# A change to a kernel

A Trainium2 kernel in raw Bass. Each change is traced through the code before it is run; then its result is given, and at the end why.

## The inputs

From the reference program:

~~~python
D_MODEL = 1024
BATCH = 1
SEQ = 256
DEPTH = 1
N_HEADS = 8
HEAD_DIM = 64
ATTN_WIDTH = N_HEADS * HEAD_DIM
KV_RANK = 128
IDX_HEADS = 8
IDX_DIM = 64
TOPK_MAX = 256
Q_BLOCK = 128
CHUNK = 128
GMLP_GROUPS = 4
GMLP_GROUP_DIM = 128
GMLP_WIDTH = GMLP_GROUPS * GMLP_GROUP_DIM
NUM_BUCKETS = 32
MAX_DISTANCE = 128
N_GROUPS = 4
EXPERTS_PER_GROUP = 8
N_EXPERTS = N_GROUPS * EXPERTS_PER_GROUP
TOP_K_INNER = 2
D_FF_EXPERT = 256
EPS = 1e-6
IN_SIZES = (ATTN_WIDTH, KV_RANK, IDX_HEADS * IDX_DIM, IDX_DIM, IDX_HEADS, GMLP_WIDTH, GMLP_WIDTH, D_MODEL, D_MODEL)
IN_COLS = ATTN_WIDTH + KV_RANK + IDX_HEADS * IDX_DIM + IDX_DIM + IDX_HEADS + 2 * GMLP_WIDTH + 2 * D_MODEL
DEPTH_2 = 2
D_RG = D_MODEL
RG_HEADS = 8
RG_HEAD_DIM = D_RG // RG_HEADS
D_ML = D_MODEL
ML_HEADS = 4
ML_HEAD_DIM = D_ML // ML_HEADS
D_MIX = D_RG + D_ML
D_IN = 2 * D_RG + 3 * D_ML
CONV_WIDTH = 4
RG_C = 8.0
ML_CHUNK = 128
_drawn_inputs = setup_inputs
def setup_inputs(seed=0):
    out = dict(first_inputs(seed))
    for name, value in second_inputs(seed + 1).items():
        if name != "x":
            out[name + "_2"] = value
    return out
def setup_inputs(seed=0):
    import zlib
    import numpy as np
    out = dict(_drawn_inputs(seed))
    spreads = {}
    factors = {'kv_norm_g': 4.859,
     'ln_v_g': 8.0,
     'ln_v_b': 8.0,
     'b_spatial': 8.0,
     'norm2_g': 3.461,
     'router_group_b': 3.947,
     'router_expert_b': 3.647,
     'final_norm_g': 5.505,
     'norm_g_2': 8.0,
     'rg_conv_b_2': 6.334,
     'rg_w_a_2': 3.06,
     'rg_b_a_2': 8.0,
     'rg_b_x_2': 8.0,
     'ml_conv_b_2': 8.0,
     'ml_w_if_2': 8.0,
     'ml_norm_g_2': 8.0,
     'final_g_2': 2.854}
    for name, (base, spread) in spreads.items():
        noise = np.random.default_rng([zlib.crc32(name.encode()), seed]).standard_normal(out[name].shape)
        drawn = base * np.exp(spread * noise) if base else spread * noise
        out[name] = __import__('jax').numpy.asarray(drawn.astype(out[name].dtype))
    for name, factor in factors.items():
        out[name] = (out[name] * factor).astype(out[name].dtype)
    return out
~~~

## The kernel

This version passes the check below. Parts that the changes do not touch are left out, as marked.

~~~python
from contextlib import ExitStack
import numpy as np
import concourse.bass as bass
from concourse import mybir
F32 = mybir.dt.float32
ALU = mybir.AluOpType
ACT = mybir.ActivationFunctionType
AX = mybir.AxisListType
P = 128
T = 256
TT = T // P
D = 1024
KB = D // P
HEADS, HD = 8, 64
RANK = 128
TOPK = min(256, T // 4)
BUCKETS = 32
GROUPS, GDIM = 4, 128
EG, EPG = 4, 8
EXPERTS = EG * EPG
FF = 256
EPS = 1e-6
LAYERS = 2
MLH, MLD = 4, 256
TAPS = 4
PAD = TAPS - 1
XW = T + 4
VW = MLD + 1
CW = 256
RING = 6
BIG = 1e30
MASKED, TAKEN = -1e38, -3e38
SCALE = HD ** -0.5
IDX_SCALE = (8 ** -0.5) * (64 ** -0.5)
C_Q, C_CKV, C_QI, C_KI, C_WI, C_U, C_V, C_GA, C_GB = 0, 512, 640, 1152, 1216, 1224, 1736, 2248, 3272
V_NORM, V_ADA, V_RCW, V_MCW, V_RCB, V_BA, V_BX, V_LAM = 0, 8, 32, 64, 96, 104, 112, 120
LOG1P = [1.0 / k for k in (17, 15, 13, 11, 9, 7, 5, 3)]
class Banks:
    def __init__(self, banks, done, free):
        self.banks, self.done, self.free = banks, done, free
        self.put, self.got, self.names = 0, 0, {}
    def acquire(self, pe, name=None):
        n = self.put
        self.put += 1
        self.names[name] = n + 1
        if n >= len(self.banks):
            pe.wait_ge(self.free, n + 1 - len(self.banks))
        return self.banks[n % len(self.banks)]
    def take(self, eng):
        n = self.got
        self.got += 1
        eng.wait_ge(self.done, n + 1)
        return self.banks[n % len(self.banks)]
    def upto(self, name):
        return self.names[name]
class Chain:
    def __init__(self, eng, sem):
        self.eng, self.sem, self.count = eng, sem, {}
    def __call__(self, ins, sem=None):
        sem = sem or self.sem
        n = self.count.get(sem.name, 0) + 1
        self.count[sem.name] = n
        ins.then_inc(sem, 1)
        self.eng.wait_ge(sem, n)
def build(nc, a, out):
    with ExitStack() as ctx:
        def sb(name, shape):
            return ctx.enter_context(nc.sbuf_tensor(name, shape, F32))
        def sem(name):
            return ctx.enter_context(nc.semaphore(name))
        psum = [ctx.enter_context(nc.psum_tensor(f"bank{i}", [P, 512], F32)) for i in range(8)]
        ring = [sb(f"ring{i}", [P, KB * CW]) for i in range(RING)]
        x = sb("x", [P, TT, D])
        hT = sb("hT", [P, KB, T])
        tmp = sb("tmp", [P, 2048])
        rxp = sb("rxp", [P, KB * XW])
        mxp = sb("mxp", [P, KB * XW])
        s0, s1, s2, s3, s4 = (sb(f"s{i}", [P, MLH * 2 * VW]) for i in range(5))
        z0, z1, s5, s6, s7 = (sb(n, [P, 2048]) for n in ("z0", "z1", "s5", "s6", "s7"))
# ... lines 80 to 82 left out
        oth_t = sb("oth", [P, 2048])
# ... lines 84 to 90 left out
        colA = sb("colA", [P, 32])
# ... lines 92 to 95 left out
        small = sb("small", [P, 64])
# ... lines 97 to 109 left out
        comb = sb("comb", [P, TT, EXPERTS])
        rt = sb("rt", [P, 128])
        desc = sb("desc", [P, EPG])
        m8 = sb("m8", [P, 8])
        lneg, labs, lsp, ly, lt = (lam[:, i, :, :] for i in range(5))
        squares = s7[:, :].rearrange("p (t d) -> p t d", t=TT)
        xn = tmp[:, :].rearrange("p (t d) -> p t d", t=TT)
        qT = s0[:, 0:1024].rearrange("p (b t) -> p b t", b=4)
# ... lines 118 to 153 left out
        heT = s5[:, 0:1024].rearrange("p (e b t) -> p e b t", e=2, b=2)
        thg = s5[:, 1024:2048].rearrange("p (e n) -> p e n", e=2)
        sg = s6[:, 0:512]
        gfin = gateB
        rxv = rxp[:, :].rearrange("p (b t) -> p b t", b=KB)
        mxv = mxp[:, :].rearrange("p (b t) -> p b t", b=KB)
        def v8(s):
            return s[:, 0:2048].rearrange("p (b t) -> p b t", b=KB)
# ... lines 162 to 179 left out
        relscr = nc.dram_tensor("rel_scratch", (HEADS, 512), F32)
        relscr_ap = relscr.ap() if hasattr(relscr, "ap") else relscr
        diag = bass.AP(relscr_ap.tensor, 0, [[1, P], [512, HEADS], [1, T]])
        def bcast(ap, n):
            return bass.AP(ap.tensor, ap.offset, [[0, P], [1, n]])
        A = Banks(psum[0:4], sem("a_done"), sem("a_free"))
        B = Banks(psum[4:8], sem("b_done"), sem("b_free"))
        slot_full = [sem(f"slot_full{i}") for i in range(RING)]
        chunk_used = sem("chunk_used")
        s_act, s_dve, s_pool = sem("act_step"), sem("dve_step"), sem("pool_step")
        S = {n: sem(n) for n in (
# ... lines 191 to 196 left out
            "rg_root", "mconv_ready", "mtanh_ready", "mc_ready", "pads_ready", "lf_wanted", "lf_ready",
            "row_wanted", "row_ready", "kw_ready", "hh_ready", "hq_ready", "y_ready",
            "adab_loaded", "layer_done", "sp_wanted", "sp_ready", "csil_wanted", "csil_tanh", "hT_ready", "ln_loaded",
            "z_used", "rg_done", "oth_ready", "ckv_ready", "rstd_used", "hb_ready")}
        def cols_of(w, c, n=CW):
            return w[:, c:c + n].rearrange("(k p) c -> p k c", p=P)
        w_in = a["w_in"][0]
        chunks = []
        def add(*parts):
            chunks.append(parts)
        full = lambda t: t[:, :].rearrange("p (k c) -> p k c", k=KB)
        def colpart(lo, n):
            return lambda t: full(t)[:, :, lo:lo + n]
# ... lines 210 to 226 left out
        def addt(*parts):
            tail.append(parts)
# ... lines 229 to 247 left out
        E0 = NB1
        L0 = NB1 + 3 * EXPERTS
        block = ctx.enter_context(nc.Block())
        nparts = [len(c) for c in chunks] + [1] * (3 * EXPERTS) + [len(c) for c in tail]
        fill_value, filled = [], [0] * RING
# ... lines 253 to 257 left out
        def _(pe):
            state = {"n": 0, "free": 0}
            def chunk(k=None):
                n = state["n"]
                state["n"] += 1
                pe.wait_ge(slot_full[n % RING], fill_value[n])
                return ring[n % RING]
            def tr(dst, src, k=P):
                return pe.transpose(dst, src, ident[0:k, 0:k])
            def transpose_x(ready, tag):
                pe.wait_ge(S["xn_ready"], ready)
                for kb in range(KB):
                    b = B.acquire(pe, f"hT{tag}{kb}")
                    for tt in range(TT):
                        m = tr(b[:, tt * P:(tt + 1) * P], xn[:, tt, kb * P:(kb + 1) * P])
                    m.then_inc(B.done, 1)
            def projT(w, m, rhs, pool, name=None, nk=KB, k0=0):
                b = pool.acquire(pe, name)
                for kb in range(nk):
                    mm = pe.matmul(b[:, 0:T], w[:, (k0 + kb) * CW + m * P:(k0 + kb) * CW + (m + 1) * P], rhs[:, kb, :],
                                   start=(kb == 0), stop=(kb == nk - 1))
                mm.then_inc(pool.done, 1)
                return mm
            def used(pool=A, mm=None):
                if mm is None:
                    chunk_free.append((pool.done, pool.put))
                else:
                    state["free"] += 1
                    mm.then_inc(chunk_used, 1)
                    chunk_free.append((chunk_used, state["free"]))
# ... lines 288 to 366 left out
            def gate_job():
                if not gate_jobs:
                    return
                j, m = gate_jobs.pop(0)
                if m == 0:
                    gst["w"] = chunk()
                projT(gst["w"], m, hT, A, f"g{2 * j + m}")
                if m == 1:
                    used()
            for h in range(HEADS + 1):
                gate_job()
                if h < HEADS:
                    o = (h % 2) * 64
                    for tt in range(TT):
# ... lines 381 to 385 left out
                        pe.matmul(b[:, 0:ns], qT[o:o + 64, h // 2, tt * P:(tt + 1) * P], kvT[o:o + 64, h // 2, 0:ns],
                                  start=False, stop=True).then_inc(B.done, 1)
                gate_job()
                if h >= 1:
# ... lines 390 to 395 left out
                    tr(b[:, P:2 * P], pn[1][:, 0:P])
                    tr(b[:, 2 * P:3 * P], pn[1][:, P:2 * P]).then_inc(A.done, 1)
                    pe.wait_ge(A.free, A.upto(f"pT{g}"))
                    b = A.acquire(pe, f"o{g}")
# ... lines 400 to 437 left out
            NR = EG + EXPERTS
# ... lines 439 to 441 left out
                              start=(kb == 0), stop=False)
                mm = pe.matmul(b[:, tt * NR:(tt + 1) * NR], ones[0:1, :], rt_b[0:1, :], start=False, stop=True)
            mm.then_inc(B.done, 1)
            pe.wait_ge(B.free, B.upto("router"))
            pe.wait_ge(A.free, A.put)
            def gate_up(e, par, wg, wu):
                if not isinstance(e, int) or e >= 2:
                    pe.wait_ge(S["he_ready"], e - 1)
                for w, bank, done in ((wg, psum[par], S["gate_done"]), (wu, psum[2 + par], S["gu_done"])):
                    pe.wait_ge(slot_full[w[0]], w[1])
                    wt = ring[w[0]]
                    for m in range(2):
                        for kb in range(KB):
                            mm = pe.matmul(bank[:, m * T:(m + 1) * T], wt[:, kb * CW + m * P:kb * CW + (m + 1) * P],
                                           hT[:, kb, :], start=(kb == 0), stop=(kb == KB - 1))
                    mm.then_inc(done, 1)
            def down(e, par, wd):
                pe.wait_ge(S["he_ready"], e + 1)
                if not isinstance(e, int) or e >= 1:
                    pe.wait_ge(S["down_out"], e * 4)
                pe.wait_ge(slot_full[wd[0]], wd[1])
                wt = ring[wd[0]][:, :].rearrange("p (k c) -> p k c", k=2)
                for tt in range(TT):
                    for hf in range(2):
                        for k in range(2):
                            mm = pe.matmul(psum[4 + 2 * tt + hf][:, :], heT[:, par, k, tt * P:(tt + 1) * P],
                                           wt[:, k, hf * 512:(hf + 1) * 512], start=(k == 0), stop=(k == 1))
                        mm.then_inc(S["down_done"], 1)
            def at(n):
                return n % RING, fill_value[n]
            def at_i(n0, i):
                return n0 % RING, i * 16 + fill_value[n0]
            gate_up(0, 0, at(E0), at(E0 + 1))
            with pe.Fori(0, (EXPERTS - 2) // 2) as i:
                for j in range(2):
                    n0 = E0 + 2 + 3 * j
                    gate_up(i * 2 + (j + 1), (j + 1) % 2, at_i(n0, i), at_i(n0 + 1, i))
                    down(i * 2 + j, j, at_i(n0 + 2, i))
            n0 = E0 + 2 + 3 * (EXPERTS - 2)
            gate_up(EXPERTS - 1, 1, at(n0), at(n0 + 1))
            down(EXPERTS - 2, 0, at(n0 + 2))
            down(EXPERTS - 1, 1, at(n0 + 3))
            state["n"] = L0
            G, U, Dn = (lambda e: (S["gate_done"], e + 1)), (lambda e: (S["gu_done"], e + 1)), \
                (lambda e: (S["down_done"], 4 * e + 4))
# ... lines 487 to 490 left out
            assert len(chunk_free) == L0
            pe.wait_ge(S["down_out"], 4 * EXPERTS)
            for l in range(LAYERS):
                pe.wait_ge(S["csil_ready"], 1)
# ... lines 495 to 508 left out
                for j in range(4):
# ... lines 510 to 513 left out
                    pe.matmul(b[:, 0:CW], ones[0:1, :], adab[0:1, j * CW:(j + 1) * CW], start=False,
                              stop=True).then_inc(A.done, 1)
                    used()
                transpose_x(3 + l, f"L{l}")
# ... lines 518 to 524 left out
                for h in range(KB):
                    pe.wait_ge(S["conv_ready"], l * KB + h + 1)
                    b = A.acquire(pe, f"ri{l}{h}")
                    pe.matmul(b[:, 0:T], w[:, h, 0:P], rxc[:, h, :], start=True, stop=True)
                    pe.matmul(b[:, T:2 * T], w[:, h, P:2 * P], rxc[:, h, :], start=True, stop=True).then_inc(A.done, 1)
                used()
                for name in ("rz", "mx"):
# ... lines 532 to 538 left out
                def headT(w, src, name):
                    for h in range(MLH):
                        b = A.acquire(pe, f"{name}{l}{h}")
                        for m in range(2):
                            for k in range(2):
                                mm = pe.matmul(b[:, m * T:(m + 1) * T], w[:, 2 * h + k, m * P:(m + 1) * P],
                                               src(2 * h + k), start=(k == 0), stop=(k == 1))
                        mm.then_inc(A.done, 1)
# ... lines 547 to 661 left out
            def load(n, parts):
                if n >= RING:
                    sp.wait_ge(*chunk_free[n - RING])
                for dst, src in parts:
                    sp.dma_start(dst(ring[n % RING]), src).then_inc(slot_full[n % RING], 16)
            for n, parts in enumerate(chunks):
                load(n, parts)
            def expert_part(e, kind):
                k = 2 if kind == "w_down" else KB
                return (lambda t: t[:, :].rearrange("p (k c) -> p k c", k=k),
                        a[kind][0, e].rearrange("(k p) c -> p k c", p=P))
# ... lines 673 to 702 left out
        def _(act):
            step = Chain(act, s_act)
            f = act.activation
            def roots(n, view):
                act.wait_ge(S["root_wanted"], n)
                step(f(view, view, ACT.Sqrt), S["root_ready"])
            def sumsq():
                for tt in range(TT):
                    step(f(squares[:, tt, :], x[:, tt, :], ACT.Square, accum_out=small[:, tt:tt + 1]), S["ssq_ready"])
            def out_copy(dst, n, func=ACT.Copy, **k):
                b = A.take(act)
                step(f(dst, b[:, 0:n], func, **k), A.free)
            act.wait_ge(S["x_loaded"], 32)
            sumsq()
            roots(1, small[:, 2:4])
            act.wait_ge(B.free, B.upto("colA"))
            step(f(csil[:, :], colA[:, 17:25], ACT.Tanh, scale=0.5), S["csil_tanh"])
            for tt in range(TT):
# ... lines 721 to 751 left out
            def gate_job():
                if gates:
                    t, m = gates.pop(0)
                    out_copy(t[:, m, :], T, ACT.Tanh, scale=0.5)
# ... lines 756 to 783 left out
                        step(f(rt[:, 12:16], src, ACT.Exp, accum_out=rt[:, 7:8]), S["exp_ready"])
                    else:
                        step(f(rt[:, 24:32], src, ACT.Exp), S["exp_ready"])
            def gate_tanh(e, par):
                act.wait_ge(S["gu_done"], e + 1)
                if isinstance(e, int) and e < 2:
                    pass
                else:
                    act.wait_ge(S["he_ready"], e - 1)
                f(thg[:, par, :], psum[par][:, :], ACT.Tanh, scale=0.5).then_inc(S["tanh_gate"], 1)
            gate_tanh(0, 0)
            gate_tanh(1, 1)
            with act.Fori(1, EXPERTS // 2) as i:
                for j in range(2):
                    gate_tanh(i * 2 + j, j)
            act.wait_ge(S["down_out"], 4 * EXPERTS)
            sumsq()
            roots(5, small[:, 2:4])
# ... lines 802 to 825 left out
                def silu_part(dst, th_dst, name):
                    for m in range(KB):
                        b = A.take(act)
                        step(f(dst[:, m, :], b[:, 0:T], ACT.Copy))
                        step(f(th_dst[:, m, :], b[:, 0:T], ACT.Tanh, scale=0.5), A.free)
# ... lines 831 to 904 left out
        def _(v):
            step = Chain(v, s_dve)
            tsc, stt, tten = v.tensor_scalar, v.scalar_tensor_tensor, v.tensor_tensor
            roots_n = {"n": 0, "ssq": 0}
            def rstd(dst, src, scale):
                roots_n["n"] += 1
                step(tsc(dst, src, scale, EPS, ALU.mult, ALU.add), S["root_wanted"])
                v.wait_ge(S["root_ready"], roots_n["n"])
                step(v.reciprocal(dst, dst))
            def norm_x(out_view):
                roots_n["ssq"] += 2
                v.wait_ge(S["ssq_ready"], roots_n["ssq"])
                rstd(small[:, 2:4], small[:, 0:2], 1.0 / D)
            def take_hT(scale, shift=None):
                for kb in range(KB):
                    b = B.take(v)
                    if shift is None:
                        step(tsc(hT[:, kb, :], b[:, 0:T], scale[:, kb:kb + 1], None, ALU.mult), B.free)
                    else:
                        step(tsc(hT[:, kb, :], b[:, 0:T], scale[:, kb:kb + 1], shift[:, kb:kb + 1], ALU.mult, ALU.add),
                             B.free)
            def log1p(dst, e, y, t):
                step(tsc(t, e, 2.0, None, ALU.add))
                step(v.reciprocal(t, t))
                step(tten(y, e, t, ALU.mult))
                step(tten(t, y, y, ALU.mult))
                step(tsc(dst, t, LOG1P[0], None, ALU.mult))
                for c in LOG1P[1:]:
                    step(stt(dst, dst, c, t, ALU.add, ALU.mult))
                step(stt(dst, dst, 1.0, y, ALU.add, ALU.mult))
                step(tsc(dst, dst, 2.0, None, ALU.mult))
            norm_x(None)
            for tt in range(TT):
                ins = tsc(xn[:, tt, :], x[:, tt, :], small[:, 2 + tt:3 + tt], None, ALU.mult)
                step(ins, S["xn_ready"]) if tt == 1 else step(ins)
# ... lines 940 to 1019 left out
                    b = B.take(v)
                    xs = x[:, tt, j * CW:(j + 1) * CW]
                    step(stt(xs, b[:, 0:CW], 0.5, xs, ALU.mult, ALU.add), B.free)
            norm_x(None)
            for tt in range(TT):
                ins = tsc(xn[:, tt, :], x[:, tt, :], small[:, 2 + tt:3 + tt], None, ALU.mult)
                step(ins, S["xn_ready"]) if tt == 1 else step(ins)
            take_hT(colA[:, 8:16])
            b = B.take(v)
            NR = EG + EXPERTS
            step(v.tensor_copy(logit[:, :, :], b[:, 0:TT * NR].rearrange("p (t n) -> p t n", t=TT)), B.free)
            v.wait_ge(S["const_ready"], 1)
            def first_max(onehot, vals, n, t1):
                step(v.tensor_reduce(t1, vals, AX.X, ALU.max))
                step(stt(onehot, vals, t1, desc[:, 0:n], ALU.is_equal, ALU.mult))
                step(v.tensor_reduce(t1, onehot, AX.X, ALU.max))
                step(tsc(onehot, desc[:, 0:n], t1, None, ALU.is_equal))
# ... lines 1037 to 1060 left out
                step(tsc(rt[:, 48:56], rt[:, 48:56], rt[:, 35:36], None, ALU.mult))
                for g in range(EG):
                    step(tsc(comb[:, tt, g * EPG:(g + 1) * EPG], rt[:, 48:56], rt[:, 36 + g:37 + g], None, ALU.mult))
            def gu(e, par):
                v.wait_ge(S["tanh_gate"], e + 1)
                v.scalar_tensor_tensor(sg[:, :], thg[:, par, :], 1.0, psum[par][:, :], ALU.add, ALU.mult) \
                    .then_inc(S["silu_ready"], 1)
                v.wait_ge(S["silu_ready"], e + 1)
                v.tensor_tensor(heT[:, par, :, :], psum[2 + par][:, :].rearrange("p (b t) -> p b t", b=2),
                                sg[:, :].rearrange("p (b t) -> p b t", b=2), ALU.mult).then_inc(S["he_ready"], 1)
                v.wait_ge(S["he_ready"], e + 1)
            def down_add(e):
                for tt in range(TT):
                    for hf in range(2):
                        k = 2 * tt + hf
                        v.wait_ge(S["down_done"], e * 4 + (k + 1))
                        if k == 0:
                            v.wait_ge(S["down_out"], e * 4)
                        xs = x[:, tt, hf * 512:(hf + 1) * 512]
                        v.scalar_tensor_tensor(xs, psum[4 + k][:, :], comb[:, tt, bass.ds(e, 1)] if not isinstance(e, int)
                                               else comb[:, tt, e:e + 1], xs, ALU.mult, ALU.add) \
                            .then_inc(S["down_out"], 1)
            gu(0, 0)
            with v.Fori(0, (EXPERTS - 2) // 2) as i:
                for j in range(2):
                    gu(i * 2 + (j + 1), (j + 1) % 2)
                    down_add(i * 2 + j)
            gu(EXPERTS - 1, 1)
            down_add(EXPERTS - 2)
            down_add(EXPERTS - 1)
            v.wait_ge(S["down_out"], 4 * EXPERTS)
            norm_x(None)
            v.wait_ge(S["gfin_loaded"], 16)
            for tt in range(TT):
                ins = stt(x[:, tt, :], x[:, tt, :], small[:, 2 + tt:3 + tt], gfin[:, :], ALU.mult, ALU.mult)
# ... lines 1096 to 1104 left out
            step(tsc(hb[:, :, :], colL[:, :, V_BA:V_BA + 2 * KB], 0.5, None, ALU.mult), S["hb_ready"])
            for l in range(LAYERS):
                step(v.tensor_copy(cBC[:, :, :], csil[:, :].unsqueeze(2).broadcast_to([P, KB, P])), S["cbc_ready"])
                norm_x(None)
                for tt in range(TT):
                    ins = tsc(xn[:, tt, :], x[:, tt, :], small[:, 2 + tt:3 + tt], None, ALU.mult)
                    step(ins, S["xn_ready"]) if tt == 1 else step(ins)
# ... lines 1112 to 1117 left out
                def conv(dst, src, wcol, bcol, m, signal):
                    step(tsc(dst[:, m, :], src[:, m, 0:T], wcol(0, m), bcol(m), ALU.mult, ALU.add))
                    for j in range(1, TAPS):
                        ins = stt(dst[:, m, :], src[:, m, j:j + T], wcol(j, m), dst[:, m, :], ALU.mult, ALU.add)
                        step(ins, signal) if j == TAPS - 1 else step(ins)
# ... lines 1123 to 1211 left out
                        xs = x[:, tt, j * CW:(j + 1) * CW]
                        ins = tten(xs, xs, hn[:, 0:CW], ALU.add)
                        step(ins, S["layer_done"]) if (j, tt) == (3, 1) else step(ins)
            norm_x(None)
            v.wait_ge(S["gfin_loaded"], 32)
            for tt in range(TT):
                step(stt(xn[:, tt, :], x[:, tt, :], small[:, 2 + tt:3 + tt], gfin[:, :], ALU.mult, ALU.mult),
                     S["layer_done"])
        @block.gpsimd
        def _(g):
# ... lines 1222 to 1229 left out
            step(g.affine_select(out=later[:, :], in_=later[:, :], compare_op=ALU.is_ge, fill=-BIG, base=0,
                                 pattern=[[1, P]], channel_multiplier=-1))
            step(g.memset(ones[:, :], 1.0))
            step(g.memset(onesr[:, :], 1.0))
            step(g.memset(sel4[:, :, :], 0.0))
            step(g.affine_select(out=sel4[:, :, :], in_=sel4[:, :, :], compare_op=ALU.not_equal, fill=1.0, base=0,
                                 pattern=[[-1, MLH], [0, P]], channel_multiplier=1))
            for k in range(EPG):
                step(g.memset(desc[:, k:k + 1], float(EPG - k)), S["const_ready"] if k == EPG - 1 else None)
            def vec(dst, name, src, s):
                g.dma_start(dst, src).then_inc(s, 16)
# ... lines 1241 to 1256 left out
                    vec(rowsL[row:row + src.shape[0], l, :], "", src, s)
                vec(rowsM[0:8, l, :], "", r8(a["ml_conv_b_2"][l]), s)
                vec(rowsM[8:16, l, :], "", r8(a["ml_norm_g_2"][l]), s)
            s = S["small_loaded"]
            NR = EG + EXPERTS
            g.dma_start(wi_w[:, :, :], cols_of(w_in, C_WI, 8)).then_inc(s, 16)
            g.dma_start(rt_w[:, :, 0:EG], cols_of(a["router_group_w"][0], 0, EG)).then_inc(s, 16)
# ... lines 1264 to 1269 left out
            g.dma_start(lng, bcast(a["ln_v_g"][0], 512)) \
                .then_inc(S["ln_loaded"], 16)
            g.dma_start(lnb, bcast(a["ln_v_b"][0], 512)).then_inc(S["ln_loaded"], 16)
            g.dma_start(bsp[0:1, :], a["b_spatial"].rearrange("a g i -> a (g i)")).then_inc(S["ln_loaded"], 16)
            g.wait_ge(B.free, B.upto("relrow"))
# ... lines 1275 to 1296 left out
            g.wait_ge(S["vln_ready"], 1)
            g.dma_start(gfin[:, :], bcast(a["final_norm_g"], D)).then_inc(S["gfin_loaded"], 16)
            g.wait_ge(S["rstd_used"], 1)
            step(g.memset(rxp[:, :], 0.0))
# ... lines 1301 to 1306 left out
            g.wait_ge(S["layer_done"], LAYERS)
            g.dma_start(gfin[:, :], bcast(a["final_g_2"], D)).then_inc(S["gfin_loaded"], 16)
def bucket_of_distance():
    n = np.maximum(T - 1 - np.arange(512), 0)
    exact = BUCKETS // 2
    nf = np.maximum(n, 1).astype(np.float32)
    large = exact + (np.log(nf / np.float32(exact)) / np.float32(np.log(128 / exact))
                     * np.float32(BUCKETS - exact)).astype(np.int32)
    bucket = np.where(n < exact, n, np.minimum(large, BUCKETS - 1))
    return (np.arange(BUCKETS)[:, None] == bucket[None, :]).astype(np.float32)
def kernel(**inputs):
# ... lines 1318 to 1321 left out
    for name, value in list(inputs.items()) + [("bucket_of_distance", bucket_of_distance())]:
        value = np.ascontiguousarray(value)
        arrays[f"in_{name}"] = value
        args[name] = nc.dram_tensor(f"in_{name}", value.shape, mybir.dt.from_np(value.dtype), kind="ExternalInput").ap()
    out = nc.dram_tensor("out", (1, T, D), F32, kind="ExternalOutput").ap()
# ... lines 1327 to 1330 left out
~~~

## The check

Each version is built for the chip and then run in the instruction-level simulator with its race detector on. The run must end, and the outputs must be finite and agree with the reference within bounds. A version can fail by a data race, a semaphore race, a deadlock, NaN or inf, wrong values, a read of memory that it has not written, or a refusal by the build. The simulator fills memory that was never written with NaN and refuses most reads of bytes that still belong to an earlier tile.

## Change 1, to the kernel above

~~~diff
--- before.py
+++ after.py
@@ -28,6 +28,8 @@
 VW = MLD + 1
 CW = 256
 RING = 6
+SLOTS = 64
+PAIRS = EXPERTS // 2
 BIG = 1e30
 MASKED, TAKEN = -1e38, -3e38
 SCALE = HD ** -0.5
@@ -111,6 +113,7 @@
         rt = sb("rt", [P, 128])
         desc = sb("desc", [P, EPG])
         m8 = sb("m8", [P, 8])
+        most = ctx.enter_context(nc.sbuf_tensor("most", [P, 1], mybir.dt.int32))
         lneg, labs, lsp, ly, lt = (lam[:, i, :, :] for i in range(5))
         squares = s7[:, :].rearrange("p (t d) -> p t d", t=TT)
         xn = tmp[:, :].rearrange("p (t d) -> p t d", t=TT)
@@ -154,6 +157,18 @@
         heT = s5[:, 0:1024].rearrange("p (e b t) -> p e b t", e=2, b=2)
         thg = s5[:, 1024:2048].rearrange("p (e n) -> p e n", e=2)
         sg = s6[:, 0:512]
+        xg = xn
+        hgT = z0[:, :].rearrange("p (q b s) -> p q b s", q=2, b=KB)
+        ye = z1[:, :].rearrange("p (q d) -> p q d", q=2)
+        combT = s7[:, 0:512].rearrange("p (q t) -> p q t", q=2)
+        pick = mxp[:, 512:1024].rearrange("p (q t s) -> p q t s", q=2, t=TT)
+        pickw = mxp[:, 1024:1536].rearrange("p (q t s) -> p q t s", q=2, t=TT)
+        slotno = mxp[:, 1536:1536 + SLOTS]
+        upto = rxp[:, 512:512 + P]
+        allone = rxp[:, 640:640 + P]
+        key = rxp[:, 768:768 + TT * EXPERTS].rearrange("p (t e) -> p t e", t=TT)
+        member = rxp[:, 832:832 + TT * EXPERTS].rearrange("p (t e) -> p t e", t=TT)
+        norm2 = oth_t[:, 1024:2048]
         gfin = gateB
         rxv = rxp[:, :].rearrange("p (b t) -> p b t", b=KB)
         mxv = mxp[:, :].rearrange("p (b t) -> p b t", b=KB)
@@ -197,6 +212,8 @@
             "rg_root", "mconv_ready", "mtanh_ready", "mc_ready", "pads_ready", "lf_wanted", "lf_ready",
             "row_wanted", "row_ready", "kw_ready", "hh_ready", "hq_ready", "y_ready",
             "adab_loaded", "layer_done", "sp_wanted", "sp_ready", "csil_wanted", "csil_tanh", "hT_ready", "ln_loaded",
+            "norm2_loaded", "routed", "most_ready", "slots_ready", "gather_done", "gather_ready", "combT_done",
+            "combT_ready", "ye_ready", "mixed",
             "z_used", "rg_done", "oth_ready", "ckv_ready", "rstd_used", "hb_ready")}
         def cols_of(w, c, n=CW):
             return w[:, c:c + n].rearrange("(k p) c -> p k c", p=P)
@@ -442,8 +459,18 @@
                               start=(kb == 0), stop=False)
                 mm = pe.matmul(b[:, tt * NR:(tt + 1) * NR], ones[0:1, :], rt_b[0:1, :], start=False, stop=True)
             mm.then_inc(B.done, 1)
-            pe.wait_ge(B.free, B.upto("router"))
+            pe.wait_ge(S["routed"], TT)
+            b = B.acquire(pe, "rank")
+            pe.matmul(b[:, 0:EXPERTS], upto, member[:, 0, :], start=True, stop=True)
+            pe.matmul(b[:, EXPERTS:2 * EXPERTS], upto, member[:, 1, :], start=True, stop=False)
+            pe.matmul(b[:, EXPERTS:2 * EXPERTS], allone, member[:, 0, :], start=False, stop=True)
+            for tt in range(TT):
+                pe.matmul(b[:, 2 * EXPERTS:3 * EXPERTS], allone, member[:, tt, :], start=(tt == 0), stop=(tt == 1))
+            pe.matmul(b[:, 3 * EXPERTS:3 * EXPERTS + SLOTS], allone, upto[:, 0:SLOTS], start=True, stop=True) \
+                .then_inc(B.done, 1)
             pe.wait_ge(A.free, A.put)
+            pe.wait_ge(S["most_ready"], 1)
+            fullest = pe.value_load(most[0:1, 0:1], min_val=0, max_val=T)
             def gate_up(e, par, wg, wu):
                 if not isinstance(e, int) or e >= 2:
                     pe.wait_ge(S["he_ready"], e - 1)
@@ -471,16 +498,100 @@
                 return n % RING, fill_value[n]
             def at_i(n0, i):
                 return n0 % RING, i * 16 + fill_value[n0]
-            gate_up(0, 0, at(E0), at(E0 + 1))
-            with pe.Fori(0, (EXPERTS - 2) // 2) as i:
-                for j in range(2):
-                    n0 = E0 + 2 + 3 * j
-                    gate_up(i * 2 + (j + 1), (j + 1) % 2, at_i(n0, i), at_i(n0 + 1, i))
-                    down(i * 2 + j, j, at_i(n0 + 2, i))
-            n0 = E0 + 2 + 3 * (EXPERTS - 2)
-            gate_up(EXPERTS - 1, 1, at(n0), at(n0 + 1))
-            down(EXPERTS - 2, 0, at(n0 + 2))
-            down(EXPERTS - 1, 1, at(n0 + 3))
+            def gather(p, q):
+                pe.wait_ge(S["slots_ready"], p * 8 + 8)
+                for hf in range(2):
+                    if not isinstance(p, int) or p >= 1:
+                        pe.wait_ge(S["gather_ready"], p * 2 - 1 + hf)
+                    for kb in range(4):
+                        for tt in range(TT):
+                            c = (4 * hf + kb) * P
+                            mm = pe.matmul(psum[hf][:, kb * P:(kb + 1) * P], xg[:, tt, c:c + P], pick[:, q, tt, :],
+                                           start=(tt == 0), stop=(tt == TT - 1))
+                    mm.then_inc(S["gather_done"], 1)
+                if isinstance(p, int) and p == 1:
+                    pe.wait_ge(S["combT_ready"], 1)
+                if not isinstance(p, int) or p >= 2:
+                    pe.wait_ge(S["down_out"], p * 8 - 8)
+                for tt in range(TT):
+                    mm = tr(psum[2][:, tt * P:(tt + 1) * P], pickw[:, q, tt, :])
+                mm.then_inc(S["combT_done"], 1)
+            def gate_up_own(e, p, q, par, wg, wu):
+                if par == 0:
+                    pe.wait_ge(S["gather_ready"], p * 2 + 2)
+                if not isinstance(e, int) or e >= 2:
+                    pe.wait_ge(S["he_ready"], e - 1)
+                for c, w, done in ((0, wg, S["gate_done"]), (2 * SLOTS, wu, S["gu_done"])):
+                    pe.wait_ge(slot_full[w[0]], w[1])
+                    wt = ring[w[0]]
+                    for m in range(2):
+                        for kb in range(KB):
+                            mm = pe.matmul(psum[3 + par][:, c + m * SLOTS:c + (m + 1) * SLOTS],
+                                           wt[:, kb * CW + m * P:kb * CW + (m + 1) * P],
+                                           hgT[:, q, kb, par * SLOTS:(par + 1) * SLOTS],
+                                           start=(kb == 0), stop=(kb == KB - 1))
+                    mm.then_inc(done, 1)
+            def down_own(e, p, par, wd):
+                pe.wait_ge(S["he_ready"], e + 1)
+                if par == 0 and (not isinstance(p, int) or p >= 1):
+                    pe.wait_ge(S["ye_ready"], p * 2)
+                pe.wait_ge(slot_full[wd[0]], wd[1])
+                wt = ring[wd[0]][:, :].rearrange("p (k c) -> p k c", k=2)
+                for hf in range(2):
+                    for k in range(2):
+                        mm = pe.matmul(psum[5 + hf][par * SLOTS:(par + 1) * SLOTS, :], heT[:, par, k, 0:SLOTS],
+                                       wt[:, k, hf * 512:(hf + 1) * 512], start=(k == 0), stop=(k == 1))
+                    mm.then_inc(S["down_done"], 2)
+            def mix(p, q, last=False):
+                pe.wait_ge(S["ye_ready"], p * 2 + 2)
+                pe.wait_ge(S["combT_ready"], p + (1 if last else 2))
+                for r in range(4):
+                    if not isinstance(p, int) or 4 * p + r >= 2:
+                        pe.wait_ge(S["down_out"], p * 8 + (2 * r - 2))
+                    pe.matmul(psum[(7, 2)[r % 2]][:, :], combT[:, q, (r // 2) * P:(r // 2 + 1) * P],
+                              ye[:, q, (r % 2) * 512:(r % 2 + 1) * 512], start=True, stop=True) \
+                        .then_inc(S["mixed"], 1)
+            def of_pair(p, n0):
+                assert RING == 6
+                return n0 % RING, p * 16 + fill_value[n0]
+            def pair(p, q):
+                n0 = E0 + 2
+                gate_up_own(p * 2 + 1, p, q, 1, of_pair(p, n0), of_pair(p, n0 + 1))
+                if not isinstance(p, int) or p >= 1:
+                    mix(p - 1, 1 - q)
+                gather(p + 1, 1 - q)
+                down_own(p * 2, p, 0, of_pair(p, n0 + 2))
+                gate_up_own(p * 2 + 2, p + 1, 1 - q, 0, of_pair(p, n0 + 3), of_pair(p, n0 + 4))
+                down_own(p * 2 + 1, p, 1, of_pair(p, n0 + 5))
+            with pe.If(fullest < SLOTS + 1):
+                gather(0, 0)
+                gate_up_own(0, 0, 0, 0, at(E0), at(E0 + 1))
+                for p in range(3):
+                    pair(p, p % 2)
+                with pe.Fori(1, (PAIRS - 2) // 2) as i:
+                    for j in range(2):
+                        pair(i * 2 + (j + 1), (j + 1) % 2)
+                n0 = L0 - 4
+                gate_up_own(EXPERTS - 1, PAIRS - 1, 1, 1, at(n0), at(n0 + 1))
+                mix(PAIRS - 2, 0)
+                down_own(EXPERTS - 2, PAIRS - 1, 0, at(n0 + 2))
+                down_own(EXPERTS - 1, PAIRS - 1, 1, at(n0 + 3))
+                mix(PAIRS - 1, 1, last=True)
+            with pe.Else():
+                gate_up(0, 0, at(E0), at(E0 + 1))
+                for e in range(2):
+                    n = E0 + 2 + 3 * e
+                    gate_up(e + 1, (e + 1) % 2, at(n), at(n + 1))
+                    down(e, e, at(n + 2))
+                with pe.Fori(1, (EXPERTS - 2) // 2) as i:
+                    for j in range(2):
+                        n0 = E0 + 2 + 3 * j
+                        gate_up(i * 2 + (j + 1), (j + 1) % 2, at_i(n0, i), at_i(n0 + 1, i))
+                        down(i * 2 + j, j, at_i(n0 + 2, i))
+                n0 = E0 + 2 + 3 * (EXPERTS - 2)
+                gate_up(EXPERTS - 1, 1, at(n0), at(n0 + 1))
+                down(EXPERTS - 2, 0, at(n0 + 2))
+                down(EXPERTS - 1, 1, at(n0 + 3))
             state["n"] = L0
             G, U, Dn = (lambda e: (S["gate_done"], e + 1)), (lambda e: (S["gu_done"], e + 1)), \
                 (lambda e: (S["down_done"], 4 * e + 4))
@@ -784,6 +895,36 @@
                         step(f(rt[:, 12:16], src, ACT.Exp, accum_out=rt[:, 7:8]), S["exp_ready"])
                     else:
                         step(f(rt[:, 24:32], src, ACT.Exp), S["exp_ready"])
+            act.wait_ge(S["most_ready"], 1)
+            fullest = act.value_load(most[0:1, 0:1], min_val=0, max_val=T)
+            def gathered(p, q):
+                if not isinstance(p, int) or p >= 2:
+                    act.wait_ge(S["gu_done"], p * 2 - 2)
+                for hf in range(2):
+                    act.wait_ge(S["gather_done"], p * 2 + (hf + 1))
+                    f(hgT[:, q, 4 * hf:4 * hf + 4, :], psum[hf][:, :].rearrange("p (b s) -> p b s", b=4), ACT.Copy) \
+                        .then_inc(S["gather_ready"], 1)
+                if not isinstance(p, int) or p >= 2:
+                    act.wait_ge(S["mixed"], p * 4 - 4)
+                act.wait_ge(S["combT_done"], p + 1)
+                f(combT[:, q, :], psum[2][:, 0:T], ACT.Copy).then_inc(S["combT_ready"], 1)
+            def tanh_own(e, par):
+                act.wait_ge(S["gu_done"], e + 1)
+                if not isinstance(e, int) or e >= 2:
+                    act.wait_ge(S["he_ready"], e - 1)
+                f(thg[:, par, 0:2 * SLOTS], psum[3 + par][:, 0:2 * SLOTS], ACT.Tanh, scale=0.5) \
+                    .then_inc(S["tanh_gate"], 1)
+            def outputs(p, q):
+                if not isinstance(p, int) or p >= 2:
+                    act.wait_ge(S["mixed"], p * 4 - 4)
+                act.wait_ge(S["down_done"], p * 8 + 8)
+                for hf in range(2):
+                    f(ye[:, q, hf * 512:(hf + 1) * 512], psum[5 + hf][:, :], ACT.Copy).then_inc(S["ye_ready"], 1)
+            def pair(p, q):
+                tanh_own(p * 2 + 1, 1)
+                gathered(p + 1, 1 - q)
+                tanh_own(p * 2 + 2, 0)
+                outputs(p, q)
             def gate_tanh(e, par):
                 act.wait_ge(S["gu_done"], e + 1)
                 if isinstance(e, int) and e < 2:
@@ -791,11 +932,22 @@
                 else:
                     act.wait_ge(S["he_ready"], e - 1)
                 f(thg[:, par, :], psum[par][:, :], ACT.Tanh, scale=0.5).then_inc(S["tanh_gate"], 1)
-            gate_tanh(0, 0)
-            gate_tanh(1, 1)
-            with act.Fori(1, EXPERTS // 2) as i:
-                for j in range(2):
-                    gate_tanh(i * 2 + j, j)
+            with act.If(fullest < SLOTS + 1):
+                gathered(0, 0)
+                tanh_own(0, 0)
+                for p in range(3):
+                    pair(p, p % 2)
+                with act.Fori(1, (PAIRS - 2) // 2) as i:
+                    for j in range(2):
+                        pair(i * 2 + (j + 1), (j + 1) % 2)
+                tanh_own(EXPERTS - 1, 1)
+                outputs(PAIRS - 1, 1)
+            with act.Else():
+                gate_tanh(0, 0)
+                gate_tanh(1, 1)
+                with act.Fori(1, EXPERTS // 2) as i:
+                    for j in range(2):
+                        gate_tanh(i * 2 + j, j)
             act.wait_ge(S["down_out"], 4 * EXPERTS)
             sumsq()
             roots(5, small[:, 2:4])
@@ -911,7 +1063,7 @@
                 step(tsc(dst, src, scale, EPS, ALU.mult, ALU.add), S["root_wanted"])
                 v.wait_ge(S["root_ready"], roots_n["n"])
                 step(v.reciprocal(dst, dst))
-            def norm_x(out_view):
+            def norm_x():
                 roots_n["ssq"] += 2
                 v.wait_ge(S["ssq_ready"], roots_n["ssq"])
                 rstd(small[:, 2:4], small[:, 0:2], 1.0 / D)
@@ -933,7 +1085,7 @@
                     step(stt(dst, dst, c, t, ALU.add, ALU.mult))
                 step(stt(dst, dst, 1.0, y, ALU.add, ALU.mult))
                 step(tsc(dst, dst, 2.0, None, ALU.mult))
-            norm_x(None)
+            norm_x()
             for tt in range(TT):
                 ins = tsc(xn[:, tt, :], x[:, tt, :], small[:, 2 + tt:3 + tt], None, ALU.mult)
                 step(ins, S["xn_ready"]) if tt == 1 else step(ins)
@@ -1020,11 +1172,14 @@
                     b = B.take(v)
                     xs = x[:, tt, j * CW:(j + 1) * CW]
                     step(stt(xs, b[:, 0:CW], 0.5, xs, ALU.mult, ALU.add), B.free)
-            norm_x(None)
-            for tt in range(TT):
-                ins = tsc(xn[:, tt, :], x[:, tt, :], small[:, 2 + tt:3 + tt], None, ALU.mult)
+            norm_x()
+            v.wait_ge(S["norm2_loaded"], 16)
+            for tt in range(TT):
+                ins = stt(xg[:, tt, :], x[:, tt, :], small[:, 2 + tt:3 + tt], norm2, ALU.mult, ALU.mult)
                 step(ins, S["xn_ready"]) if tt == 1 else step(ins)
-            take_hT(colA[:, 8:16])
+            for kb in range(KB):
+                b = B.take(v)
+                step(v.tensor_copy(hT[:, kb, :], b[:, 0:T]), B.free)
             b = B.take(v)
             NR = EG + EXPERTS
             step(v.tensor_copy(logit[:, :, :], b[:, 0:TT * NR].rearrange("p (t n) -> p t n", t=TT)), B.free)
@@ -1061,6 +1216,49 @@
                 step(tsc(rt[:, 48:56], rt[:, 48:56], rt[:, 35:36], None, ALU.mult))
                 for g in range(EG):
                     step(tsc(comb[:, tt, g * EPG:(g + 1) * EPG], rt[:, 48:56], rt[:, 36 + g:37 + g], None, ALU.mult))
+                step(tsc(member[:, tt, :], comb[:, tt, :], 0.0, None, ALU.is_gt), S["routed"])
+            b = B.take(v)
+            step(tten(key[:, :, :], b[:, 0:2 * EXPERTS].rearrange("p (t e) -> p t e", t=TT), member[:, :, :],
+                      ALU.mult))
+            step(v.tensor_copy(slotno, b[:, 3 * EXPERTS:3 * EXPERTS + SLOTS]))
+            step(v.tensor_reduce(rt[:, 0:1], b[:, 2 * EXPERTS:3 * EXPERTS], AX.X, ALU.max), B.free)
+            step(v.tensor_copy(most[:, :], rt[:, 0:1]), S["most_ready"])
+            fullest = v.value_load(most[0:1, 0:1], min_val=0, max_val=T)
+            def slots(p, q):
+                if not isinstance(p, int) or p >= 2:
+                    v.wait_ge(S["combT_done"], p - 1)
+                for tt in range(TT):
+                    for j in range(2):
+                        e = p * 2 + j
+                        es = slice(e, e + 1) if isinstance(e, int) else bass.ds(e, 1)
+                        js = slice(j * SLOTS, (j + 1) * SLOTS)
+                        tsc(pick[:, q, tt, js], slotno, key[:, tt, es], None, ALU.is_equal) \
+                            .then_inc(S["slots_ready"], 1)
+                        tsc(pickw[:, q, tt, js], slotno, key[:, tt, es], comb[:, tt, es], ALU.is_equal, ALU.mult) \
+                            .then_inc(S["slots_ready"], 1)
+            def gu_own(e, par):
+                v.wait_ge(S["tanh_gate"], e + 1)
+                n = 2 * SLOTS
+                stt(sg[:, 0:n], thg[:, par, 0:n], 1.0, psum[3 + par][:, 0:n], ALU.add, ALU.mult) \
+                    .then_inc(S["silu_ready"], 1)
+                v.wait_ge(S["silu_ready"], e + 1)
+                tten(heT[:, par, :, 0:SLOTS], psum[3 + par][:, n:2 * n].rearrange("p (b t) -> p b t", b=2),
+                     sg[:, 0:n].rearrange("p (b t) -> p b t", b=2), ALU.mult).then_inc(S["he_ready"], 1)
+                v.wait_ge(S["he_ready"], e + 1)
+            def mix_add(p):
+                for r in range(4):
+                    v.wait_ge(S["mixed"], p * 4 + (r + 1))
+                    if r == 0 and not (isinstance(p, int) and p == 0):
+                        v.wait_ge(S["down_out"], p * 8)
+                    xs = x[:, r // 2, (r % 2) * 512:(r % 2 + 1) * 512]
+                    tten(xs, psum[(7, 2)[r % 2]][:, :], xs, ALU.add).then_inc(S["down_out"], 2)
+            def pair(p, q):
+                gu_own(p * 2 + 1, 1)
+                if not isinstance(p, int) or p >= 1:
+                    mix_add(p - 1)
+                if not isinstance(p, int) or p + 2 < PAIRS:
+                    slots(p + 2, q)
+                gu_own(p * 2 + 2, 0)
             def gu(e, par):
                 v.wait_ge(S["tanh_gate"], e + 1)
                 v.scalar_tensor_tensor(sg[:, :], thg[:, par, :], 1.0, psum[par][:, :], ALU.add, ALU.mult) \
@@ -1074,22 +1272,40 @@
                     for hf in range(2):
                         k = 2 * tt + hf
                         v.wait_ge(S["down_done"], e * 4 + (k + 1))
-                        if k == 0:
+                        if k == 0 and not (isinstance(e, int) and e == 0):
                             v.wait_ge(S["down_out"], e * 4)
                         xs = x[:, tt, hf * 512:(hf + 1) * 512]
                         v.scalar_tensor_tensor(xs, psum[4 + k][:, :], comb[:, tt, bass.ds(e, 1)] if not isinstance(e, int)
                                                else comb[:, tt, e:e + 1], xs, ALU.mult, ALU.add) \
                             .then_inc(S["down_out"], 1)
-            gu(0, 0)
-            with v.Fori(0, (EXPERTS - 2) // 2) as i:
-                for j in range(2):
-                    gu(i * 2 + (j + 1), (j + 1) % 2)
-                    down_add(i * 2 + j)
-            gu(EXPERTS - 1, 1)
-            down_add(EXPERTS - 2)
-            down_add(EXPERTS - 1)
+            with v.If(fullest < SLOTS + 1):
+                slots(0, 0)
+                slots(1, 1)
+                gu_own(0, 0)
+                for p in range(3):
+                    pair(p, p % 2)
+                with v.Fori(1, (PAIRS - 4) // 2) as i:
+                    for j in range(2):
+                        pair(i * 2 + (j + 1), (j + 1) % 2)
+                for p in range(PAIRS - 3, PAIRS - 1):
+                    pair(p, p % 2)
+                gu_own(EXPERTS - 1, 1)
+                mix_add(PAIRS - 2)
+                mix_add(PAIRS - 1)
+            with v.Else():
+                gu(0, 0)
+                for e in range(2):
+                    gu(e + 1, (e + 1) % 2)
+                    down_add(e)
+                with v.Fori(1, (EXPERTS - 2) // 2) as i:
+                    for j in range(2):
+                        gu(i * 2 + (j + 1), (j + 1) % 2)
+                        down_add(i * 2 + j)
+                gu(EXPERTS - 1, 1)
+                down_add(EXPERTS - 2)
+                down_add(EXPERTS - 1)
             v.wait_ge(S["down_out"], 4 * EXPERTS)
-            norm_x(None)
+            norm_x()
             v.wait_ge(S["gfin_loaded"], 16)
             for tt in range(TT):
                 ins = stt(x[:, tt, :], x[:, tt, :], small[:, 2 + tt:3 + tt], gfin[:, :], ALU.mult, ALU.mult)
@@ -1105,7 +1321,7 @@
             step(tsc(hb[:, :, :], colL[:, :, V_BA:V_BA + 2 * KB], 0.5, None, ALU.mult), S["hb_ready"])
             for l in range(LAYERS):
                 step(v.tensor_copy(cBC[:, :, :], csil[:, :].unsqueeze(2).broadcast_to([P, KB, P])), S["cbc_ready"])
-                norm_x(None)
+                norm_x()
                 for tt in range(TT):
                     ins = tsc(xn[:, tt, :], x[:, tt, :], small[:, 2 + tt:3 + tt], None, ALU.mult)
                     step(ins, S["xn_ready"]) if tt == 1 else step(ins)
@@ -1212,7 +1428,7 @@
                         xs = x[:, tt, j * CW:(j + 1) * CW]
                         ins = tten(xs, xs, hn[:, 0:CW], ALU.add)
                         step(ins, S["layer_done"]) if (j, tt) == (3, 1) else step(ins)
-            norm_x(None)
+            norm_x()
             v.wait_ge(S["gfin_loaded"], 32)
             for tt in range(TT):
                 step(stt(xn[:, tt, :], x[:, tt, :], small[:, 2 + tt:3 + tt], gfin[:, :], ALU.mult, ALU.mult),
@@ -1230,6 +1446,10 @@
             step(g.affine_select(out=later[:, :], in_=later[:, :], compare_op=ALU.is_ge, fill=-BIG, base=0,
                                  pattern=[[1, P]], channel_multiplier=-1))
             step(g.memset(ones[:, :], 1.0))
+            step(g.memset(allone, 1.0))
+            step(g.memset(upto, 1.0))
+            step(g.affine_select(out=upto, in_=upto, compare_op=ALU.is_ge, fill=0.0, base=0, pattern=[[1, P]],
+                                 channel_multiplier=-1))
             step(g.memset(onesr[:, :], 1.0))
             step(g.memset(sel4[:, :, :], 0.0))
             step(g.affine_select(out=sel4[:, :, :], in_=sel4[:, :, :], compare_op=ALU.not_equal, fill=1.0, base=0,
@@ -1257,6 +1477,7 @@
                     vec(rowsL[row:row + src.shape[0], l, :], "", src, s)
                 vec(rowsM[0:8, l, :], "", r8(a["ml_conv_b_2"][l]), s)
                 vec(rowsM[8:16, l, :], "", r8(a["ml_norm_g_2"][l]), s)
+            g.dma_start(norm2, bcast(a["norm2_g"][0], D)).then_inc(S["norm2_loaded"], 16)
             s = S["small_loaded"]
             NR = EG + EXPERTS
             g.dma_start(wi_w[:, :, :], cols_of(w_in, C_WI, 8)).then_inc(s, 16)
~~~

### Trace

1. The hunks, in order.
 - Constants: `SLOTS = 64`, `PAIRS = 16`.
 - `most`, int32 [P,1].
 - Views: `xg` on tmp, `hgT` on z0, `ye` on z1, `combT` on s7, `pick`/`pickw`/`slotno` on mxp, `upto`/`allone`/`key`/`member` on rxp, `norm2` on oth_t.
 - Ten semaphores.
 - PE: a "rank" bank in B, `value_load`, a branch with gather, gate/up, down and mix on banks 0-7, and the old path with its first trips unrolled.
 - ACT and DVE: matching branches.
 - DVE: `norm_x()` loses its argument; `hT` becomes a plain copy, since norm2 is now in `xg`.
 - Pool: memsets of `allone` and `upto`, and a DMA of `norm2`.

2. View sizes. `hgT` is 2*8*128 = 2048 and `ye` is 2*1024 = 2048. `pick` and `pickw` are 2*2*128 = 512 each, and `slotno` ends at 1600 of 2080. `combT` is 512. `member` ends at 896. None of these overlap. New SBUF is only four bytes per partition plus padding.

3. Are the rank numbers right? `upto[p,j]` keeps 1 where j-p >= 0, so `upto` as stationary gives an inclusive prefix count. The second token tile adds `allone` times the first. The slot row sums to j+1, giving 1..64. `key` is rank times membership, so nonmembers have 0 and match no slot. The groups in the bank run one after another, and each opens with `start=True`. The Trainium skill's PSUM page says this clears bits and not data, so finished columns survive. The one group that is added to, 32:64, has no other start in between.

4. Who orders the constants? Each Pool memset is stepped before the final `const_ready`. DVE waits on that, then signals `routed`; PE waits for 2 and reads `member`. This order closes.

5. Does removing the wait on `B.upto("router")` expose a bank? DVE copies the router bank, then the rank bank, and only then raises `most_ready`. PE and ACT both wait for it, and PE also waits for `A.free`. B.put and B.got each grow by one.

6. Weight ring. SP's order is g0,u0, then g(e+1),u(e+1),d(e). `pair(p)` reads E0+2+6p through E0+7+6p, in that order. Six chunks of one part each give +16 per pair, matching `of_pair`. The tail is L0-4 = E0+92 = E0+2+3*30. Each down raises `down_done` twice by 2, so `4 * e + 4` still means expert e is finished.

7. Trip counts. PE and ACT run p = 0,1,2, then i = 1..6 gives 3..14, with pair 15 by hand. DVE loops i = 1..5, p = 3..12, then 13 and 14. `slots` reaches 15 from p=13 and is skipped at 14. Parity (j+1)%2 gives 1 for p=3 and 0 for p=4. Total `down_out` is 16*8 = 128, equal to `4 * EXPERTS`.

8. Bank 2 holds transposes and odd mixes. Middle trip p=5: `gather(6)` waits `down_out` 40, the end of `mix_add(4)`. Earlier, `mix(4)` waited `combT_ready` 6, so ACT had left bank 2 with pair 5's transpose. Then `mix(5)` waits 7, after the pair 6 copy. First trip: `gather(1)` waits `combT_ready` 1. Last: `mix(15)` waits 16, which is all that exist. Within a mix, 8p+2r-2 is exactly the bank's previous DVE reader.

9. Buffer reuse.
 - `slots(p)` waits `combT_done` p-1, the transposes of p-2. Its gather precedes them, and the TensorE page states that matmuls complete in program order.
 - `hgT` waits `gu_done` 2p-2, the last expert of pair p-2.
 - `combT` and `ye` wait `mixed` 4p-4, the end of mix p-2.
 - heT is rewritten after `tanh_gate` e+1, which needs gate/up e, issued after down e-2.
 - Banks 3 and 4 wait `he_ready` e-1.
 - Banks 5 and 6 wait `ye_ready` 2p. Their par halves start at partitions 0 and 64, separate quadrants, and ACT reads after `down_done` 8p+8, when both are written.

10. Does a cycle form at p=5? ACT's `gathered(6)` needs `mixed` 20, from `mix(4)`. PE issues that before `gather(6)`. `mix(4)` needs `ye_ready` 10 from ACT's previous pair and `combT_ready` 6 from `gathered(5)`. `mix_add(4)` comes after `gu_own(11)`, fed by ACT's first act of the pair. `slots(7)` needs `combT_done` 6, from `gather(5)` in the pair before. No cycle.

11. The old path: e=0,1 are unrolled with `at`, the loop starts at i=1, and `at_i` adds i*16 as before. DVE skips only a wait for zero. All three engines read the same `most`, so they branch alike.

12. Operand rules: `tensor_scalar` has two float32 pointer scalars, `key` and `comb`, and the mix add has one PSUM input. Both are legal. `norm2` is waited for at 16 before use.

13. Lifetimes of borrowed memory. `combT` in s7 meets `squares` only after `down_out` 128. `g.wait_ge(S["rstd_used"], 1)` then `step(g.memset(rxp[:, :], 0.0))` overwrites `upto` and `member`. Does `rstd_used` come before the router? Its increment is left out, as are phase-one views of rxp, mxp, z0, z1 and oth_t. If it were raised during attention, the memset would race with `member`. If raised where the final rstd is consumed, the order closes. The printed lines show no such early signal, so this stays a risk and not a finding.

14. Weighing: counts, parities, banks and ring values agree in first, middle and last trips, on both branches. The riskiest new access is `member`/`upto` in rxp against the Pool memset. Only the `rstd_used` wait can close it, and its incrementer is unseen. The next is bank 2, closed by `combT_ready` p+2 and `down_out` 8p-8. The forecast is a pass, with an rxp race as the main alternative.

Verdict before the run: it passes the check (chance of passing: 66 in 100).

### Result

The version passed the check.

## Why change 1 passed

A near version failed with a data race:

~~~text
PsumBankConflict: PSUM bank conflict (core 0): PE WRITE(bank2) and the earlier Activation READ(bank2) both use PSUM bank 2, partitions 0-31, and nothing orders them: the earlier instruction is Activation instruction #109 and engine PE is only synchronized with Activation instructions through #108.
Prior Instruction I-4732 : ACT Activation wait:S[combT_done]>=1 out=[dt.float32@s7_set:[[2048, 128], [1, 256]]] in=[dt.float32@bank2_set:[[512, 128], [1, 256]], 0, 1, 0] func=ActivationFunctionType.Copy  update:S[combT_ready]++1
[cut]
~~~

From that version to this one:

~~~diff
--- before.py
+++ after.py
@@ -510,4 +510,6 @@
                                            start=(tt == 0), stop=(tt == TT - 1))
                     mm.then_inc(S["gather_done"], 1)
+                if isinstance(p, int) and p == 1:
+                    pe.wait_ge(S["combT_ready"], 1)
                 if not isinstance(p, int) or p >= 2:
                     pe.wait_ge(S["down_out"], p * 8 - 8)
~~~

The tightest place is PSUM bank 2 between `gather(0, 0)` and `gather(1, 1)`. ACT copies pair 0's weights from `psum[2]` into `combT`, after its two `hgT` copies. Before writing bank 2 again, `gather(1, 1)` waits for `gather_ready` 1 and 2, which are only those two copies. `mix` does not run at p = 0, so no `combT_ready` wait comes from it, and the `down_out` wait starts at p = 2. The closing line is `pe.wait_ge(S["combT_ready"], 1)` under `p == 1`.

The near version lacks it. Its message names Activation #109, which waits `combT_done` >= 1 and reads `bank2`, with PE synchronized only through #108, matching the second `gather_ready` copy. The PE write is cut from the message; it is likely the first transpose of `gather(1, 1)`.

From p = 2, `down_out` 8p-8 implies `mix_add(p - 2)`, and that mix had waited `combT_ready` p, the copy of pair p-1. The rule is that a PE write and an ACT read of one bank and quadrant need an order. It stands in the message and in the Trainium skill's PSUM page, which makes a collision a hardware error on the chip. Here the wait supplies the order.

The trace in hindsight. The forecast was right. Step 8 decided it: `gather(1)` waits `combT_ready` 1, `gather(6)` waits `down_out` 40, and `mix(5)` waits `combT_ready` 7; all recount correctly. Step 3 is wrong in one clause: columns 32:64 are not the one group that is added to. The total in columns 64:96 is also built by two matmuls, with `start=(tt == 0)`; no other start comes between those two either, so the step's conclusion stands. Step 14 ranked the rxp memset above bank 2, while the near failure was on bank 2. Step 13 rested on the left-out increment of `rstd_used` and on left-out earlier views; the pass settles that doubt for the simulated run only. Step 6's statement of SP's order also rested partly on left-out lines, though the unrolled PE reads agree with it. The branches depend on `fullest`; which one the checked inputs took is not printed, though the near version's message shows the new branch running there.

To carry over. When a software pipeline gives one PSUM bank two uses, list the wait that orders each overwrite after the previous reader, and check the first trips separately, because a wait that arrives through a stage skipped at p = 0 protects nothing there.
